# A change to a kernel

A Trainium2 kernel in raw Bass. Each change is traced through the code before it is run; then its result is given, and at the end why.

## The inputs

From the reference program:

~~~python
D_MODEL = 1024
BATCH = 1
SEQ = 512
DEPTH = 2
GRID_W = 64
CTX_LEN = 256
EPS = 1e-6
N_MOD = 6
ATTN_HEADS = 8
ATTN_KV_HEADS = 2
HEAD_DIM = 64
AXIS_DIM = HEAD_DIM // 2
ROPE_THETA = 10000.0
Q_BLOCK = 128
SSM_HEADS = 8
SSM_HEAD_DIM = 64
SSM_D_INNER = SSM_HEADS * SSM_HEAD_DIM
SSM_GROUPS = 2
SSM_STATE = 64
SSM_CONV_W = 3
SSM_CHUNK = 128
SSM_CONV_DIM = SSM_D_INNER + 2 * SSM_GROUPS * SSM_STATE
Q_DIM = ATTN_HEADS * HEAD_DIM
KV_DIM = ATTN_KV_HEADS * HEAD_DIM
IDX_K = Q_DIM
IDX_V = IDX_K + KV_DIM
IDX_Z = IDX_V + KV_DIM
IDX_XBC = IDX_Z + SSM_D_INNER
IDX_DT = IDX_XBC + SSM_CONV_DIM
IN_PROJ_DIM = IDX_DT + 2 * SSM_HEADS
MIX_OUT_DIM = Q_DIM + SSM_D_INNER
SC_CONV_W = 3
FFN_HIDDEN = -(-(8 * D_MODEL) // (3 * 256)) * 256
N_EVEN = (DEPTH + 1) // 2
N_ODD = DEPTH // 2
DEPTH_2 = 1
RWKV_HEADS = 16
RWKV_DIM = RWKV_HEADS * HEAD_DIM
DECAY_LORA = 64
AAA_LORA = 64
GATE_LORA = 160
GN_EPS = HEAD_DIM * 1e-5
DIL_GROUPS = ((128, 1), (512, 4), (2048, 16))
def setup_inputs(seed=0):
    out = dict(first_inputs(seed))
    for name, value in second_inputs(seed + 1).items():
        if name != "x":
            out[name + "_2"] = value
    return out
def setup_inputs(seed=0):
    import zlib
    import numpy as np
    out = dict(_drawn_inputs(seed))
    spreads = {}
    factors = {'ctx': 3.714,
     'hy_q_norm': 8.0,
     'hy_k_norm': 8.0,
     'hy_conv_b': 6.76,
     'hy_d_skip': 7.593,
     'hy_ssm_norm': 3.781,
     'norm_mix_g_2': 4.506,
     'w2_2': 3.586,
     'a0_2': 4.531,
     'k_k_2': 28.87,
     'k_a_2': 3.186,
     'gn_w_2': 39.382,
     'gn_b_2': 42.418,
     'norm_x_g_2': 8.0,
     'norm_mem_g_2': 8.0,
     'norm_ffn_g_2': 15.73,
     'norm_final_g_2': 7.531}
    for name, (base, spread) in spreads.items():
        noise = np.random.default_rng([zlib.crc32(name.encode()), seed]).standard_normal(out[name].shape)
        drawn = base * np.exp(spread * noise) if base else spread * noise
        out[name] = jnp.asarray(drawn.astype(out[name].dtype))
    for name, factor in factors.items():
        out[name] = (out[name] * factor).astype(out[name].dtype)
    return out
~~~

## The kernel

This version passes the check below. Parts that the changes do not touch are left out, as marked.

~~~python
from contextlib import ExitStack
import concourse.bass as bass
import numpy as np
from concourse import mybir
F32 = mybir.dt.float32
F32R = mybir.dt.float32r
ALU = mybir.AluOpType
ACT = mybir.ActivationFunctionType
AXX = mybir.AxisListType.X
AXXY = mybir.AxisListType.XY
ds = bass.ds
P = 128
D = 1024
KD = D // P
T = 512
TC = 256
TA = T + TC
NT, NC, NA = T // P, TC // P, TA // P
# ... lines 19 to 21 left out
HEAD = 64
# ... lines 23 to 27 left out
XBC_TILES = 6
# ... lines 29 to 41 left out
DIL_UNITS = 9
DIL_GROUPS = ((128, 1), (512, 4), (2048, 16))
NG = len(DIL_GROUPS)
HPG = 4
def crossed(u):
    return u < 2 * NG and u % NG == 1
# ... lines 48 to 54 stand in the diff
FT2 = FFN2 // P
U_K, U_V, U_Z, U_X = 2, 5, 6, 10
STEPS = NPAIR * NT
FILLS = ([("z", j, U_Z + j) for j in range(1, NPAIR)] + [(part, j, U_X + j) for j in range(XBC_TILES) for part in ("lat", "ctx")]
# ... lines 59 to 70 left out
XA_UNITS = ([(0, "q", j) for j in range(XH)] + [(0, "k", j) for j in range(XH)] + [(0, "v", j) for j in range(XH)]
# ... lines 72 to 128 left out
class Progress:
    def __init__(self, sem, steps, loop=False):
        self.sem, self.steps, self.n = sem, steps.split(), len(steps.split())
        self.credit, self.at = self.n if loop else 0, 0
    def done(self, step, i=0):
        return i * self.n + (self.credit + self.steps.index(step) + 1)
    def before(self, step, i):
        assert self.credit
        return i * self.n + (self.steps.index(step) + 1)
    def step(self, name):
        assert self.steps[self.at % self.n] == name, (name, self.steps[self.at % self.n])
        self.at += 1
        return 1
class Later:
    def __init__(self, progress):
        self.sem, self.of = progress.sem, progress
    def done(self, step, i=0):
        return i * self.of.n + (self.of.credit + self.of.n + self.of.steps.index(step) + 1)
    def step(self, name):
        return self.of.step(name)
class Ring:
# ... lines 150 to 163 left out
    def arrived(self, name, u, i=0):
        _, land, per, within, n = self.stages[name]
# ... lines 166 to 168 left out
        base, _, _, _, n = self.stages[name]
        return i * (n // SLOTS) + ((base + u) // SLOTS + 1)
    def used(self, name, u, i=0):
        base, _, _, _, n = self.stages[name]
# ... lines 173 to 193 left out
    def __init__(self, prog, name, shifted, parts=False, early=False):
# ... lines 195 to 209 left out
    def __init__(self, prog, name, dve_steps, act_steps=""):
# ... lines 211 to 234 left out
def two_blocks(nc, a, consts_d, bias_d, out):
    ctx = ExitStack()
    with ctx:
# ... lines 238 to 245 left out
        def prog(name, steps, loop=False):
            return Progress(sem(name), steps, loop)
        def cut(tensor, at, *shape):
            n = int(np.prod(shape))
            view = tensor[:, at:at + n]
            if len(shape) == 1:
                return view
            names = "abcd"[:len(shape)]
            return view.rearrange(f"p ({' '.join(names)}) -> p {' '.join(names)}", **{k: v for k, v in zip(names, shape)})
        def part(name, byte, at, *shape):
            tensor = nc.alloc_sbuf_tensor_at(name, [P, int(np.prod(shape))], F32R, offset=byte + 4 * at)
            return cut(tensor, 0, *shape)
        def mid(ap, n):
            return ap.unsqueeze(1).broadcast_to([ap.shape[0], n, ap.shape[1]])
        def last(ap, n):
            return ap.unsqueeze(len(ap.shape)).broadcast_to([*ap.shape, n])
        PS = ctx.enter_context(nc.psum_tensor("PS", [P, 8, BANK], F32))
        bank = [PS[:, b, :] for b in range(8)]
# ... lines 264 to 266 left out
        const, _at = {}, 0
# ... lines 268 to 270 left out
        IDENT, ONES, PAIR_ONES = const["ident"], const["ones"], const["pair_ones"]
# ... lines 272 to 276 left out
        HXF = sb("HXF", KD * TA)
        HX = HXF[:, :].rearrange("p (k t) -> p k t", k=KD)
        XN = cut(HXF, 0, KD, T)
# ... lines 280 to 284 left out
        ROOT, RSTD = ROOTS[:, 0:TA], ROOTS[:, TA:2 * TA]
# ... lines 286 to 307 left out
        ZS = top(NPAIR, T)
        XS = top(XBC_TILES, TA)
        DT = {n: top(2, NA, 8) for n in ("x", "neg", "abs", "e", "u", "l", "corr", "dt", "dta", "acs", "dte", "wdt", "dcy")}
        BIAS_DT, ALOG, SKIPS, SKIP = top(16), top(16), top(8), top(NPAIR)
# ... lines 312 to 317 left out
        QRAW, KT, VT, XB = t_hy(NPAIR, T), t_hy(TA), t_hy(NA, P), t_hy(XBC_TILES, TA + 4)
# ... lines 319 to 321 left out
        KRAW = cut(ARENA, 4 * T, TA)
        ROPE1, ROPE2 = cut(ARENA, 4 * T + TA, T), cut(ARENA, 5 * T + TA, T)
        QSQ, KSQ = cut(ARENA, low + 6528 + KD * TC, NPAIR, T), cut(ARENA, low + 6528 + KD * TC + NPAIR * T, TA)
        AW = cut(ARENA, KD * T + NPAIR * T, AW_SLOTS, D)
        SILU_WIDE = W[:, SLOTS - 1, KD * VDT:KD * VDT + KD * 32].rearrange("p (k n) -> p k n", n=32)
        CONV = [t_hy(TA + 2)] + [XB[:, j, 0:TA + 2] for j in range(XBC_TILES - 1)]
        t_ss = arena(low)
# ... lines 329 to 335 stand in the diff
        row_loads = []
        def row(name, src, r0=0, c0=0):
            n, w = src.shape
            at = COL[name] + r0
            row_loads.append((ROWS[at % P:at % P + n, at // P, c0:c0 + w], src))
# ... lines 341 to 365 left out
        consts_in, rows_in, ctx_in, dt_in, bc_in, stored, rows_clear, mem_in, lead_in, tables_in = (
# ... lines 367 to 424 left out
        cv_dve = prog("cv_dve", " ".join(f"a{j} b{j} c{j}" for j in range(XBC_TILES)))
# ... lines 426 to 435 stand in the diff
        xw_dve = prog("xw_dve", " ".join(f"x{d}{i}" for i in range(NPAIR) for d in range(2)))
        sl_dve = prog("sl_dve", "xdt0 xdt1 m0 df2 m1 df3 "
                      "f_c0 b_c1 f_0 b_3 f_1 b_2 f_2 b_1 f_3 b_0 m2 m3 h0 h1 y gy", loop=True)
# ... lines 439 to 484 left out
        rw_pe, rw_act, rw_dve, rw_pool = (prog(f"rw_{e}", rw_steps[e], loop=True) for e in ("pe", "act", "dve", "pool"))
        go_dve = prog("go_dve", "grs0 grs1 yn yb out", loop=True)
        rz_pe, rz_act, rz_dve, rz_pool = (prog(f"rz_{e}", rz_steps[e]) for e in ("pe", "act", "dve", "pool"))
        dbias_in = [sem(f"dbias_in{e}") for e in range(2)]
        dw_in, dw_used = sem("dw_in"), sem("dw_used")
# ... lines 490 to 497 stand in the diff
        dl_pool = prog("dl_pool", " ".join(f"l{u}" for u in range(2, DIL_UNITS)))
        dl_dve = prog("dl_dve", "b0 max0 " + dil_steps(lambda n: (f"b{n + 1} max{n + 1} " if n + 1 < DIL_STEPS else "") + f"inv{n} p{n}"))
# ... lines 500 to 528 left out
        XNH, XNL = part("XNH", arena_at, 0, KD, T), part("XNL", hxf_at, 0, KD, T)
# ... lines 530 to 535 left out
        CG, VPAD = cut(ARENA, (KD + 8) * T, 2, T), cut(ARENA, (KD + 10) * T, 2, T + 2)
# ... lines 537 to 551 left out
        RQ, GT, DH, ST, YS, YP = t_rw(NT, P), t_rw(NCHUNK, P), t_rw(NCHUNK, HEAD), t_rw(NCHUNK, HEAD), t_rw(T), t_rw(T)
        YC, CSQ, BV = MIXD, RK, KR
# ... lines 554 to 560 stand in the diff
        DL_TURN = (3, 4, 6)
        def score_rows(n):
            return cut(ROOTS, 0, NG, T) if n == DIL_STEPS - 1 else SD[:, n % 3, :, :]
        RWF = part("RWF", w_at, 0, SLOTS, SLOT)
# ... lines 565 to 592 left out
        MN, MEM = cut(ARENA, MN_AT, KD, TC), cut(HXF, KD * T, KD, TC)
        MNH, MNL = part("MNH", arena_at, (5 * KD + 4) * T, KD, TC), part("MNL", arena_at, MN_AT, KD, TC)
        OXH, OXL = part("OXH", arena_at, 0, KD, T), part("OXL", arena_at, KD * T, KD, T)
# ... lines 596 to 607 left out
        def norm_act(act, st, src, sq, tokens, b, dst=None, gain=None, shift=None, ready=None, weight=None, eps=0):
# ... lines 609 to 611 left out
        def norm_act_squares(act, st, src, sq, ready=None, weight=None):
# ... lines 613 to 621 left out
        def norm_act_out(act, st, dst=None, gain=None, shift=None):
            for step in st.act_steps:
# ... lines 624 to 628 left out
                else:
# ... lines 630 to 634 left out
                    normed, hi, _ = st.split
# ... lines 636 to 650 left out
        def scaled_act(act, st, src, dst, gain, sq, ready, weight=None, ks=range(KD)):
# ... lines 652 to 694 left out
        def norm_dve(dve, st, src, dst, tokens, gain=None):
# ... lines 696 to 715 left out
        def unit_product(pe, name, u, i, dst, rhs, kts, start=True, stop=True, width=P, ready=None):
# ... lines 717 to 722 left out
        def split_product(pe, name, u, i, dst, hi, lo, kts, start=True, stop=True, ready=None):
# ... lines 724 to 733 left out
        def split_pair(pe, name, i, dst, st, hi, lo, apart=4):
# ... lines 735 to 759 left out
        def _(sp):
# ... lines 761 to 909 left out
            for u, (half, kind, j) in enumerate(XA_UNITS):
                src = a["xa_wq_2" if kind == "q" else "xa_wkv_2"][0]
# ... lines 912 to 939 left out
        def _(pool):
# ... lines 941 to 944 left out
            for dst, src in row_loads[lead_loads:]:
                nc.gpsimd.dma_start(dst, src).then_inc(rows_in, 16)
            nc.gpsimd.dma_start(BIAS_DT, a["hy_dt_bias"][0].rearrange("d h -> (d h)").partition_broadcast(P)).then_inc(dt_in, 16)
            nc.gpsimd.dma_start(ALOG, a["hy_a_log"][0].rearrange("d h -> (d h)").partition_broadcast(P)).then_inc(dt_in, 16)
# ... lines 949 to 976 stand in the diff
            pool.wait_ge(dn_dve[1].sem, dn_dve[1].done("f3", 1))
            nc.gpsimd.dma_start(x_kept, X.rearrange("p k t -> p (k t)")).then_inc(kept, 16)
            def weight_low(slot, buf, p_act, high, p_pool, step, at=0):
                pool.wait_ge(p_act.sem, p_act.done(high, at))
                for own, high_part, low_part_ in weight_parts(slot, buf):
                    ins = nc.gpsimd.tensor_tensor(low_part_, own, high_part, ALU.subtract)
                ins.then_inc(p_pool.sem, p_pool.step(step))
# ... lines 984 to 1011 left out
            for e in range(2):
                nc.gpsimd.dma_start(DBIAS[:, e, :, :], by_pair[0, e]).then_inc(dbias_in[e], 16)
# ... lines 1014 to 1017 left out
            pool.wait_ge(go_dve.sem, go_dve.done("out", RW_PAIRS - 1))
# ... lines 1019 to 1033 stand in the diff
            pool.wait_ge(kept, 48)
            nc.gpsimd.dma_start(X.rearrange("p k t -> p (k t)"), x_kept).then_inc(kept, 16)
# ... lines 1036 to 1042 left out
        def _(pe):
# ... lines 1044 to 1049 left out
            def turned_in(m):
# ... lines 1051 to 1059 left out
                for n in range(4):
                    src = XTOK0[:, n, m * P:(m + 1) * P] if m < KD else CTOK0[:, n % 2, (2 * (m - KD) + n // 2) * P:][:, 0:P]
# ... lines 1062 to 1165 left out
            def scores(g):
                i, qt = divmod(g, NT)
                if g:
                    pe.wait_ge(at_act.sem, at_act.done(f"exp{g - 1}1"))
                halves = [slice(e * HEAD, (e + 1) * HEAD) for e in range(2)]
                for e, h in enumerate(halves):
                    nc.tensor.matmul(bank[2 * e], QRAW[h, i, qt * P:(qt + 1) * P], KT[h, 0:T], start=True, stop=True)
                for e, h in enumerate(halves):
                    mm = nc.tensor.matmul(bank[2 * e + 1][:, 0:TC], QRAW[h, i, qt * P:(qt + 1) * P], KT[h, T:TA], start=True, stop=True)
                mm.then_inc(at_pe.sem, at_pe.step(f"s{g}"))
# ... lines 1176 to 1230 left out
            def values(i):
                pe.wait_ge(at_act.sem, at_act.done(f"pt{NT * i + NT - 1}1"))
                if i:
                    pe.wait_ge(at_act.sem, at_act.done(f"o{i - 1}"))
                for c in range(NA):
                    for e in range(2):
                        h = slice(e * HEAD, (e + 1) * HEAD)
                        mm = nc.tensor.matmul(bank[6][h, :], VT[:, c, h], PT[:, e, c, :], start=(c == 0), stop=(c == NA - 1))
                    if i == NPAIR - 1 and 2 <= c < NA - 1:
                        wide_block(range(c + 2, c + 3))
                mm.then_inc(at_pe.sem, at_pe.step(f"pv{i}"))
                if i == NPAIR - 1:
                    wide_block(range(KD - 1, KD))
# ... lines 1244 to 1266 left out
            pe.wait_ge(dt_dve.sem, dt_dve.done("dta"))
            flat = lambda x: x.rearrange("p d c h -> p d (c h)")
            for d in range(2):
                mm = nc.tensor.matmul(bank[7][:, d * 48:(d + 1) * 48], const["tri_b" if d else "tri_f"], flat(DT["dta"])[:, d, :],
                                      start=True, stop=True)
            mm.then_inc(ss_pe.sem, ss_pe.step("acs"))
            nc.tensor.matmul(bank[7][:, 96:192], ONES, DT["dta"].rearrange("p d c h -> p (d c h)"),
                                        start=True, stop=True).then_inc(ss_pe.sem, ss_pe.step("tot"))
            pe.wait_ge(cv_act.sem, cv_act.done(f"s{NPAIR - 1}"))
            for c in range(NA):
                if c == 2:
                    block_columns(ADA_LAST)
                for j in range(NPAIR):
                    mm = nc.tensor.transpose(bank[c][:, j * P:(j + 1) * P], XS[:, j, c * P:(c + 1) * P], IDENT)
                mm.then_inc(ss_pe.sem, ss_pe.step(f"tx{c}"))
            for c in range(NA):
                if c == 0:
# ... lines 1284 to 1305 stand in the diff
                mm.then_inc(gn_pe.sem, gn_pe.step(f"ssq{g}"))
            for i in range(NPAIR):
                def mixed(o, ks):
# ... lines 1309 to 1314 stand in the diff
                        mm = nc.tensor.matmul(bank[6 + o], tiles(sl)[:, NPAIR * o + k, :], MIX[:, k, :], start=(k == 0), stop=(k == NPAIR - 1))
                    if ks[-1] == NPAIR - 1:
                        if o == 0:
                            mm.then_inc(sl_pe.sem, sl_pe.step("h0"))
                        else:
                            mm.then_inc(freed[sl], 1)
                def running(q, n=i):
                    signal = rp_pe if q < 2 else sl_pe
                    pe.wait_ge(sl_pool.sem, sl_pool.done(f"d{q}", n))
                    if q < 2:
                        pe.wait_ge(sl_dve.sem, sl_dve.before(f"df{q + 2}", n))
                        pe.wait_ge(sl_act.sem, sl_act.before(f"ea{q + 2}", n))
# ... lines 1327 to 1329 left out
                    nc.tensor.matmul(bank[q % 2], ONES, DIAG[:, q % 2, :, :].rearrange("p c t -> p (c t)"),
                                                start=True, stop=True).then_inc(signal.sem, signal.step(f"f{q}"))
                if i == 0:
# ... lines 1333 to 1338 stand in the diff
                for c in range(NA):
                    mm = nc.tensor.matmul(banks(2, 3)[0:HEAD, c * 2 * P:(c + 1) * 2 * P], BPAIR[:, c, :],
                                          XW[:, c, :, :].rearrange("p d x -> p (d x)"), start=True, stop=True)
                mm.then_inc(sl_pe.sem, sl_pe.step("st"))
# ... lines 1343 to 1345 left out
                pe.wait_ge(sl_dve.sem, sl_dve.before("y", i))
# ... lines 1347 to 1361 left out
                pe.wait_ge(sl_pool.sem, sl_pool.done("ce1", i))
# ... lines 1363 to 1376 left out
                pe.wait_ge(sl_pool.sem, sl_pool.done("ce3", i))
# ... lines 1378 to 1707 left out
            pair_pass(RW_PAIRS - 1, 0, rz_pe, rz_act, rz_dve, rz_pool, False)
# ... lines 1709 to 1715 stand in the diff
                if n == 8:
                    pe.wait_ge(dl_act.sem, dl_act.done(f"u{2 * NG - 1}"))
                for g in range(NG):
                    mm = nc.tensor.matmul(bank[g][:, 0:(qt + 1) * P], own[halves[e ^ crossed(g)], g, qt * P:(qt + 1) * P], own[halves[e ^ crossed(g)], NG + g, 0:(qt + 1) * P], start=True, stop=True)
                mm.then_inc(dl_pe.sem, dl_pe.step(f"s{n}"))
            def turn(n, g):
                if g == 0:
# ... lines 1723 to 1744 stand in the diff
                    if u == 1:
                        pe.wait_ge(dl_act.sem, dl_act.done("e8"))
                        pe.wait_ge(rz_pool.sem, rz_pool.done("l1"))
                    else:
                        pe.wait_ge(dl_act.sem, dl_act.done(f"v{u - 1}" if u > 2 * NG else f"u{u - 1}"))
# ... lines 1750 to 1753 left out
            def memory_turned(m):
                if m:
                    pe.wait_ge(mem_act.sem, mem_act.done(f"e{m - 1}"))
                else:
                    pe.wait_ge(mem_in, 16)
                    pe.wait_ge(dl_act.sem, dl_act.done(f"v{DIL_UNITS - 1}"))
                for n in range(4):
                    c0 = (2 * m + n // 2) * P
                    mm = nc.tensor.transpose(bank[7][:, n * P:(n + 1) * P], MEMTOK[:, n % 2, c0:c0 + P], IDENT)
                mm.then_inc(mem_pe.sem, mem_pe.step(f"t{m}"))
            scores(0)
            fill(1, range(KD))
            scores(1)
# ... lines 1767 to 1774 stand in the diff
                if n in DIL_FILL:
                    fill(DIL_FILL[n], range(0, 3))
                for g in range(NG):
                    turn(n, g)
                    if n in DIL_FILL:
# ... lines 1780 to 1786 stand in the diff
                for n, (hi, lo) in enumerate(paired):
# ... lines 1788 to 1872 left out
            def scores(n):
                half, e, qt = n // 8, n // 4 % 2, n % 4
                if n % 8 == 0:
                    pe.wait_ge(xa_dve.sem, xa_dve.done("q11" if half else "q03"))
                    pe.wait_ge(xa_dve.sem, xa_dve.done("k11" if half else "k03"))
                elif n == 12:
                    pe.wait_ge(xa_dve.sem, xa_dve.done("k13"))
                if n >= 2:
                    pe.wait_ge(xa_act.sem, xa_act.done(f"exp{n - 2}"))
                for f in range(2):
                    mm = nc.tensor.matmul(bank[4 + n % 2][:, 0:TC], QX[half][:, 2 * e + f, qt * P:(qt + 1) * P], KX[half][:, 2 * e + f, :], start=(f == 0), stop=(f == 1))
                mm.then_inc(xa_pe.sem, xa_pe.step(f"s{n}"))
# ... lines 1885 to 1891 left out
            def values(m):
                half, e = divmod(m, 2)
                pe.wait_ge(xa_act.sem, xa_act.done(f"t{4 * m + 3}"))
                pe.wait_ge(xa_act.sem, xa_act.done(f"v{half}1"))
                if m:
                    pe.wait_ge(xa_dve.sem, xa_dve.done(f"o{m - 1}"))
                for f in range(2):
                    for c in range(NC):
                        col0 = (2 * e + f) * P
                        mm = nc.tensor.matmul(bank[2 + f], VX[half][:, c, col0:col0 + P], PX[:, e, c, :], start=(c == 0), stop=(c == NC - 1))
                mm.then_inc(xa_pe.sem, xa_pe.step(f"pv{m}"))
# ... lines 1903 to 1987 left out
        def _(act):
# ... lines 1989 to 2070 left out
            for g in range(STEPS):
                i, qt = divmod(g, NT)
# ... lines 2073 to 2088 left out
                if kind == "lat":
                    act.wait_ge(at_pe.sem, at_pe.done(f"l{j}"))
                    dst, src = XB[:, j, 1:T + 1], bank[7]
                elif kind:
                    act.wait_ge(freed[ring.slot("hy_in", u)], ring.used("hy_in", u))
                    dst, src = (ZS[:, j, :], bank[7]) if kind == "z" else (XB[:, j, T + 3:TA + 3], bank[7][:, 0:TC])
# ... lines 2095 to 2104 left out
                if qt == NT - 1:
                    act.wait_ge(at_pe.sem, at_pe.done(f"pv{i}"))
# ... lines 2107 to 2111 left out
                conv_out(j)
# ... lines 2113 to 2124 stand in the diff
            def group_root(g, b):
                act.wait_ge(gn_pe.sem, gn_pe.done(f"ssq{g}"))
                nc.scalar.activation(GROOT[:, g, :], bank[b], ACT.Sqrt, bias=EPSC[:, 0:1], scale=1.0 / (2 * P)).then_inc(gn_act.sem, gn_act.step(f"root{g}"))
            for i in range(NPAIR):
                for q in range(4):
# ... lines 2130 to 2132 left out
                    if q < 2:
                        act.wait_ge(sl_pool.sem, sl_pool.before(f"ce{q + 2}", i))
# ... lines 2135 to 2171 left out
            def weight_high(slot, buf, p_act, step):
                for own, high_part, _ in weight_parts(slot, buf):
                    ins = nc.scalar.activation(high_part, own, ACT.Copy)
# ... lines 2175 to 2236 left out
            def pair_pass(i, at, p_pe, p_act, p_dve, ahead):
# ... lines 2238 to 2309 left out
                else:
                    nc.scalar.activation(DIL1[:, 0, :], X[:, KD - 1, :], ACT.Copy).then_inc(dl_act.sem, dl_act.step("u0"))
# ... lines 2312 to 2314 left out
            for i in range(RW_PAIRS - 1):
# ... lines 2316 to 2327 stand in the diff
                act.wait_ge(landed[s], ring.arrived("dil", u))
                weight_high(s, "C" if u % 2 else "A", dl_act, f"h{u}")
            act.wait_ge(rz_pe.sem, rz_pe.done("t8"))
            nc.scalar.activation(DIL0[:, 8, :], bank[7], ACT.Copy).then_inc(dl_act.sem, dl_act.step("e8"))
# ... lines 2332 to 2335 left out
            for n in range(DIL_STEPS):
                if n + 1 < DIL_STEPS:
# ... lines 2338 to 2340 left out
                if n in turned_after:
# ... lines 2342 to 2353 stand in the diff
                    if DIL_FILL[n] + 2 < DIL_UNITS:
                        dilated_high(DIL_FILL[n] + 2)
# ... lines 2356 to 2359 left out
            for step, hi, x in merge_parts:
                if step == "a0":
                    head_pair(1)
                    act.wait_ge(dl_act.sem, dl_act.done("o1"))
# ... lines 2364 to 2394 left out
            def head_out(m):
                act.wait_ge(xa_pe.sem, xa_pe.done(f"pv{m}"))
                ins = nc.scalar.activation(OXH[:, 2 * m:2 * m + 2, :], PS[:, 2:4, :], ACT.Copy)
                ins.then_inc(xa_act.sem, xa_act.step(f"o{m}"))
            exps(0)
            for n in range(XA_STEPS):
                e, qt = n // 4 % 2, n % 4
# ... lines 2402 to 2433 left out
        def _(dve):
# ... lines 2435 to 2531 left out
            for b in range(2):
                ins = nc.vector.tensor_copy(VT[:, 3 * b:3 * b + 3, :], value_dt(b)[:, :, 0:P])
            ins.then_inc(hy_dve.sem, hy_dve.step("v"))
            dve.wait_ge(dt_in, 48)
            for b in range(2):
                for d in range(2):
                    ins = nc.vector.tensor_tensor(DT["x"][:, d, 3 * b:3 * b + 3, :], value_dt(b)[:, :, P + d * 8:P + (d + 1) * 8],
# ... lines 2539 to 2553 left out
            def convolution(j):
                dve.wait_ge(at_act.sem, at_act.done(f"e{4 + 2 * j}"))
                out_ = CONV[j]
                for w, step in enumerate("abc"):
                    src, wcol = XB[:, j, w:w + TA + 2], col("conv_w", w * XBC_TILES + j)
                    if w == 0:
                        if j > 1:
                            dve.wait_ge(cv_dve.sem, cv_dve.done(f"c{j - 1}"))
                        ins = nc.vector.tensor_scalar(out_, src, wcol, None, ALU.mult)
                    else:
                        dve.wait_ge(cv_dve.sem, cv_dve.done(f"{'abc'[w - 1]}{j}"))
                        ins = nc.vector.scalar_tensor_tensor(out_, src, wcol, out_, ALU.mult, ALU.add)
# ... lines 2566 to 2615 left out
            for d in range(2):
                ins = nc.vector.scalar_tensor_tensor(DT["dta"][:, d, :, :], DT["dt"][:, d, :, :], -1.0, mid(ALOG[:, d * 8:(d + 1) * 8], NA),
                                                     ALU.mult, ALU.mult)
            ins.then_inc(dt_dve.sem, dt_dve.step("dta"))
            dve.wait_ge(dt_dve.sem, dt_dve.done("dta"))
            dve.wait_ge(ss_pe.sem, ss_pe.done("tot"))
            nc.vector.tensor_copy(fl("acs"), bank[7][:, 0:96]).then_inc(dt_dve.sem, dt_dve.step("acs"))
            dve.wait_ge(dt_dve.sem, dt_dve.done("acs"))
            ts(fl("neg"), fl("acs"), -1.0, None, ALU.mult).then_inc(dt_dve.sem, dt_dve.step("less"))
# ... lines 2625 to 2642 stand in the diff
                nc.vector.reciprocal(GRSTD[:, g, :], GROOT[:, g, :]).then_inc(gn_dve.sem, gn_dve.step(f"rstd{g}"))
# ... lines 2644 to 2648 left out
            def weighted_tokens(n):
                xt = XTOK[:, :, n * P:(n + 1) * P].rearrange("p c (e x) -> p c e x", e=2)
                for d in range(2):
                    tt(XW[:, :, d, :].rearrange("p c (e x) -> p c e x", e=2), xt, last(DT["wdt"][:, d, 0:NA, 2 * n:2 * n + 2], HEAD),
                       ALU.mult).then_inc(xw_dve.sem, xw_dve.step(f"x{d}{n}"))
            for i in range(NPAIR):
                pair = lambda n, d, c0, c1: last(DT[n][:, d, c0:c1, ds(i * 2, 2)], HEAD)
                xt = XTOK[:, :, ds(i * P, P)].rearrange("p c (e x) -> p c e x", e=2)
# ... lines 2657 to 2662 stand in the diff
                    dve.wait_ge(summed.sem, summed.done(f"f{q}", n))
                    tt(DIFF[:, q % 2, :].rearrange("p (c t) -> p c t", t=P), bank[q % 2].rearrange("p (c t) -> p c t", t=P),
                       DT["acs"][:, d, 0:NT, ds(n * 2 + e, 1)].broadcast_to([P, NT, P]), ALU.min).then_inc(signal.sem, signal.step(f"df{q}"))
                def decayed(q):
                    d = q // 2
                    dve.wait_ge(sl_act.sem, sl_act.done(f"l{q}", i))
                    tt(MSSD[:, q, :, :], DIFF[:, q % 2, :].rearrange("p (c t) -> p c t", t=P),
                                   CBM[:, ds(i // 2, 1), d, :, :].rearrange("p a c t -> p (a c) t"), ALU.mult).then_inc(sl_dve.sem, sl_dve.step(f"m{q}"))
# ... lines 2671 to 2679 left out
                def state(step, d, dst, src, c, before=None):
                    if src is not None:
                        dve.wait_ge(sl_dve.sem, sl_dve.done(before, i))
                    for e in range(2):
                        h = slice(e * HEAD, (e + 1) * HEAD)
                        own = banks(2, 3)[0:HEAD, (2 * c + d) * P:(2 * c + d + 1) * P][:, h]
                        if src is None:
                            ins = nc.vector.tensor_copy(HT[0:HEAD, d, dst, h], own)
                        else:
                            ins = nc.vector.scalar_tensor_tensor(HT[0:HEAD, d, dst, h], HT[0:HEAD, d, src, h], DT["dcy"][0:HEAD, d, c, ds(i * 2 + e, 1)],
# ... lines 2690 to 2899 left out
                tt(decayed_a[:, :, :, 1:CHUNK], two(NK)[:, :, :, 1:CHUNK], two(E1)[:, :, :, 0:CHUNK - 1], ALU.mult).then_inc(p_dve.sem, p_dve.step("at"))
# ... lines 2901 to 3011 left out
            pair_pass(final, (rw_act, final - 1, lambda step: go_dve.done(step, final - 1)), 0, rz_pe, rz_act, rz_dve, False)
# ... lines 3013 to 3024 stand in the diff
                    dve.wait_ge(dl_pe.sem, dl_pe.done(f"t{n - 3}{NG - 1}"))
                stt(own(n), PS[:, 0:NG, 0:w], HEAD ** -0.5, DBIAS[:, e, :, T - w:T], ALU.mult, ALU.add).then_inc(dl_dve.sem, dl_dve.step(f"b{n}"))
            def row_max(n):
                at = n % 8
                dve.wait_ge(dl_dve.sem, dl_dve.done(f"b{n}"))
                nc.vector.tensor_reduce(NEGMAX2[:, at:at + 1], own(n), AXXY, ALU.max, negate=True).then_inc(dl_dve.sem, dl_dve.step(f"max{n}"))
# ... lines 3031 to 3062 left out
            for u in range(2):
# ... lines 3064 to 3070 stand in the diff
            nc.vector.reciprocal(XROOT, XROOT).then_inc(one_dve.sem, one_dve.step("rstd"))
# ... lines 3072 to 3089 left out
            for o in range(KD):
# ... lines 3091 to 3101 left out
                for step in mem_turn(o):
                    k = int(step[1:])
                    if step.startswith("n"):
                        ins = stt(MN[:, k, :], MEM[:, k, :], col("norm_mem2", k), RSTD[:, 0:TC], ALU.mult, ALU.mult)
                    else:
                        dve.wait_ge(norm_mem2.act.sem, norm_mem2.act.done(f"hi{k}"))
                        ins = tt(MNL[:, k, :], MN[:, k, :], MNH[:, k, :], ALU.subtract)
                    ins.then_inc(norm_mem2.dve.sem, norm_mem2.dve.step(step))
            def query(u):
                half, _, j = XA_UNITS[u]
# ... lines 3112 to 3114 left out
            def key(u):
                half, _, j = XA_UNITS[u]
# ... lines 3117 to 3207 left out
~~~

## The check

Each version is built for the chip and then run in the instruction-level simulator with its race detector on. The run must end, and the outputs must be finite and agree with the reference within bounds. A version can fail by a data race, a semaphore race, a deadlock, NaN or inf, wrong values, a read of memory that it has not written, or a refusal by the build. The simulator fills memory that was never written with NaN and refuses most reads of bytes that still belong to an earlier tile.

## Change 1, to the kernel above

~~~diff
--- before.py
+++ after.py
@@ -48,7 +48,9 @@
 def dil_arrived(u):
     return sum(64 if crossed(v) else 32 for v in range(u + 1))
 DIL_STEPS = 16
-DIL_FILL = {0: 2, 1: 3, 2: 4, 3: 5, 5: 6, 7: 7, 9: 8}
+def dil_step(n):
+    return n // 8, n % 2, n // 2 % 4
+DIL_FILL = {0: 2, 1: 3, 2: 4, 3: 5, 4: 6, 6: 7, 8: 8}
 DIL_MEM = {11: 0, 12: 1, 13: 2, 14: 3}
 XH = 4
 FFN2 = 4096
@@ -329,7 +331,7 @@
         BTOK, CBM, XDT, XW = t_ss(NA, P), t_ss(2, 2, NT, P), t_ss(2, NT, P), t_ss(NA, 2, P)
         DIAG, DIFF, MSSD, CE = t_ss(2, NT, P), t_ss(2, T), t_ss(4, NT, P), t_ss(4, T)
         HT, EACS, BPAIR, YSSD = t_ss(2, NT, P), t_ss(2, T), t_ss(NA, HEAD), t_ss(T)
-        XTOK, BC0 = cut(HXF, 0, NA, T), cut(HXF, NA * T, 2, 2, TA)
+        XTOK, BC0 = cut(HXF, 0, NA, T), cut(HXF, NA * T, 2, TA)
         XN_SQ, CX_SQ = HX[:, :, 0:T], HX[:, :, T:TA]
         t_gn = arena(26624)
         GSQ, GROOT, GRSTD = t_gn(NPAIR, T), t_gn(2, T), t_gn(2, T)
@@ -426,10 +428,10 @@
         cv_act = prog("cv_act", " ".join(f"s{j}" for j in range(XBC_TILES)))
         dt_dve = prog("dt_dve", "skip wide neg abs u d r ru corr pos sp dt dta acs less tot wdt")
         dt_act = prog("dt_act", "aexp e l dte dcy")
-        ss_pe = prog("ss_pe", "acs tot " + " ".join(f"tx{c}" for c in range(NA)) + " tb0 tb1 cb0 cb1")
-        ss_act = prog("ss_act", "tx0 tx2 tx4 tb0 tb1")
-        ss_dve = prog("ss_dve", "tx1 tx3 tx5 cb0 cb1")
-        sl_pool = prog("sl_pool", "b d0 d1 d2 d3 ce0 ce1 ce2 ce3", loop=True)
+        ss_pe = prog("ss_pe", "acs tot " + " ".join(f"tx{c}" for c in range(NA)) + " tb0 tb1 cb")
+        ss_act = prog("ss_act", "tx0 tx2 tb0 tb1")
+        ss_dve = prog("ss_dve", "tx1 tx3 tx5 tx4 cb0 cb1")
+        sl_pool = prog("sl_pool", "d0 d1 b d2 d3 ce0 ce1 ce2 ce3", loop=True)
         sl_pe = prog("sl_pe", "st f2 f3 h0 y", loop=True)
         rp_pe, rp_dve = prog("rp_pe", "f0 f1", loop=True), prog("rp_dve", "df0 df1", loop=True)
         sl_act = prog("sl_act", "ea0 l0 ea1 l1 ea2 l2 ea3 l3", loop=True)
@@ -490,8 +492,8 @@
         dil_steps = lambda names: " ".join(names(n) for n in range(DIL_STEPS))
         dil_turns = lambda n: " ".join(f"t{n}{g}" for g in range(NG))
         turned_after = {n + 1: u for n, u in DIL_FILL.items() if u >= 2 * NG}
-        dl_pe = prog("dl_pe", "s0 s1 " + dil_steps(lambda n: (f"s{n + 2} " if n + 3 < DIL_STEPS else "") + (f"s{n + 3} " if n + 4 == DIL_STEPS else "") + (f"pv{n // 4 - 1} " if n and n % 4 == 0 else "")
-                                                   + (f"v{turned_after[n]} " if n in turned_after else "") + dil_turns(n)) + " pv3")
+        dl_pe = prog("dl_pe", "s0 s1 " + dil_steps(lambda n: (f"s{n + 2} " if n + 3 < DIL_STEPS else "") + (f"pv{n // 2 - 1} " if n and n % 2 == 0 else "") + (f"s{n + 3} " if n + 4 == DIL_STEPS else "")
+                                                   + (f"v{turned_after[n]} " if n in turned_after else "") + dil_turns(n)) + f" pv{DIL_STEPS // 2 - 1}")
         dl_act = prog("dl_act", "u0 e8 h2 exp0 u1 h3 " + dil_steps(lambda n: (f"exp{n + 1} " if n + 1 < DIL_STEPS else "") + ("o0 " if n == 8 else "")
                                                                 + (f"v{turned_after[n]} " if n in turned_after else "") + dil_turns(n)
                                                                 + (f" u{DIL_FILL[n]}" + (f" h{DIL_FILL[n] + 2}" if DIL_FILL[n] + 2 < DIL_UNITS else "") if n in DIL_FILL else "")) + " o1")
@@ -554,7 +556,7 @@
         LORA = NK, BB, RK
         DIL0 = t_rw(DIL_UNITS, T)
         t_dl = arena(KD * T)
-        YA, DBIAS, SD, PTD, DIL1 = t_dl(2, T), t_dl(2, NG, T), t_dl(3, NG, T), t_dl(NG, NT, T), t_dl(DIL_UNITS, T)
+        YA, DBIAS, SD, PTD, DIL1 = t_dl(2, T), t_dl(2, NG, T), t_dl(3, NG, T), t_dl(4, NG, NT, P), t_dl(DIL_UNITS, T)
         MEMTOK = t_dl(NC, D)
         assert KD * T + 2 * T + 5 * NG * T + NG * NT * T + DIL_UNITS * T + NC * D <= NARENA - DIL_UNITS * T
         DIL = (DIL0, DIL1)
@@ -949,28 +951,34 @@
             nc.gpsimd.dma_start(SKIPS, a["hy_d_skip"][0].partition_broadcast(P)).then_inc(dt_in, 16)
             pool.wait_ge(at_pe.sem, at_pe.done(f"pv{NPAIR - 1}"))
             pool.wait_ge(cv_act.sem, cv_act.done(f"s{XBC_TILES - 1}"))
-            for part in range(2):
-                for g in range(2):
-                    nc.gpsimd.dma_start(BC0[0:HEAD, part, g, :], XS[g * HEAD:(g + 1) * HEAD, 4 + part, :]).then_inc(bc_in, 16)
             pool.wait_ge(dt_dve.sem, dt_dve.done("dta"))
-            pool.wait_ge(ss_act.sem, ss_act.done("tb1"))
             for i in range(NPAIR):
+                def decay_rows(q, n=i):
+                    d, e = divmod(q, 2)
+                    if q < 2:
+                        pool.wait_ge(sl_pe.sem, sl_pe.before(f"f{q + 2}", n))
+                    else:
+                        pool.wait_ge(rp_pe.sem, rp_pe.done(f"f{q - 2}", n))
+                    nc.gpsimd.tensor_tensor(
+                        DIAG[:, q % 2, :, :], mid(const["tri_b" if d else "tri_f"], NT),
+                        DT["dta"][:, d, 0:NT, ds(n * 2 + e, 1)].broadcast_to([P, NT, P]), ALU.mult).then_inc(sl_pool.sem, sl_pool.step(f"d{q}"))
+                decay_rows(0)
+                decay_rows(1)
+                if i == 0:
+                    for g in range(2):
+                        nc.gpsimd.dma_start(BC0[0:HEAD, g, :], XS[g * HEAD:(g + 1) * HEAD, 5, :]).then_inc(bc_in, 16)
+                    pool.wait_ge(ss_act.sem, ss_act.done("tb1"))
                 pool.wait_ge(sl_pe.sem, sl_pe.before("st", i))
                 nc.gpsimd.tensor_copy(BPAIR, BTOK[:, :, ds((i // 2) * HEAD, HEAD)]).then_inc(sl_pool.sem, sl_pool.step("b"))
-                for q in range(4):
-                    d, e = divmod(q, 2)
-                    if q < 2:
-                        pool.wait_ge(sl_pe.sem, sl_pe.before(f"f{q + 2}", i))
-                    else:
-                        pool.wait_ge(rp_pe.sem, rp_pe.done(f"f{q - 2}", i))
-                    nc.gpsimd.tensor_tensor(
-                        DIAG[:, q % 2, :, :], mid(const["tri_b" if d else "tri_f"], NT),
-                        DT["dta"][:, d, 0:NT, ds(i * 2 + e, 1)].broadcast_to([P, NT, P]), ALU.mult).then_inc(sl_pool.sem, sl_pool.step(f"d{q}"))
+                decay_rows(2)
+                decay_rows(3)
                 pool.wait_ge(sl_pe.sem, sl_pe.before("y", i))
+                if i == 0:
+                    pool.wait_ge(bc_in, 32)
                 for q in range(4):
                     pool.wait_ge(sl_act.sem, sl_act.done(f"ea{q}", i))
                     nc.gpsimd.tensor_tensor(
-                        CE[0:HEAD, q, :], BC0[0:HEAD, 1, ds(i // 2, 1), 0:T].rearrange("p a t -> p (a t)"), EACS[0:HEAD, q % 2, :],
+                        CE[0:HEAD, q, :], BC0[0:HEAD, ds(i // 2, 1), 0:T].rearrange("p a t -> p (a t)"), EACS[0:HEAD, q % 2, :],
                         ALU.mult).then_inc(sl_pool.sem, sl_pool.step(f"ce{q}"))
             for st in (norm_ffn[0], norm_sc, norm_ffn[1], norm_mix2):
                 scaled_pool(pool, st, SQ_MIX2)
@@ -1019,15 +1027,14 @@
             nc.gpsimd.dma_start(MEMTOK, a["mem_2"][0].rearrange("(n p) d -> p n d", p=P)).then_inc(mem_in, 16)
             def dilated_low(u):
                 weight_low(ring.slot("dil", u), "C" if u % 2 else "A", dl_act, f"h{u}", dl_pool, f"l{u}")
-            for u in range(2, 7):
+            for u in range(2, 8):
                 dilated_low(u)
-            pool.wait_ge(dl_dve.sem, dl_dve.done("b3"))
+            pool.wait_ge(dl_dve.sem, dl_dve.done("b6"))
             nc.gpsimd.dma_start(DBIAS[:, 0, :, :], by_pair[1, 0]).then_inc(dbias_in[0], 16)
-            dilated_low(7)
             pool.wait_ge(dl_dve.sem, dl_dve.done("b7"))
             nc.gpsimd.dma_start(DBIAS[:, 1, :, :], by_pair[1, 1]).then_inc(dbias_in[1], 16)
             dilated_low(8)
-            pool.wait_ge(dl_pe.sem, dl_pe.done("pv1"))
+            pool.wait_ge(dl_pe.sem, dl_pe.done("pv3"))
             pool.wait_ge(kept, 32)
             nc.gpsimd.dma_start(XROOT, root_kept).then_inc(kept, 16)
             pool.wait_ge(mp_dve.sem, mp_dve.done(f"y{KD - 1}"))
@@ -1284,22 +1291,20 @@
                     pe.wait_ge(cv_act.sem, cv_act.done(f"s{NPAIR}"))
                     pe.wait_ge(blocks_dve.sem, blocks_dve.done(f"b{len(ADA_BLOCKS) - 1}"))
                 if c == 4:
-                    pe.wait_ge(ss_act.sem, ss_act.done("tx0"))
-                mm = nc.tensor.transpose(bank[6 if c < 4 else 0][:, (c % 4) * P:(c % 4 + 1) * P], XS[:, 4, c * P:(c + 1) * P], IDENT)
+                    pe.wait_ge(ss_dve.sem, ss_dve.done("tx3"))
+                dst = bank[6 if c < 4 else 3][:, c % 4 * P:(c % 4 + 1) * P]
+                mm = nc.tensor.transpose(dst, XS[:, 4, c * P:(c + 1) * P], IDENT)
                 if c in (3, 5):
                     mm.then_inc(ss_pe.sem, ss_pe.step(f"tb{c // 4}"))
-            pe.wait_ge(bc_in, 64)
-            for g in range(2):
-                before = ss_act if g else ss_dve
-                pe.wait_ge(before.sem, before.done(f"tx{1 + g}"))
-                for c in range(NT):
-                    t = slice(c * P, (c + 1) * P)
-                    mm = nc.tensor.matmul(bank[1 + g][:, t], BC0[0:HEAD, 0, g, t], BC0[0:HEAD, 1, g, t], start=True, stop=True)
-                mm.then_inc(ss_pe.sem, ss_pe.step(f"cb{g}"))
-            pe.wait_ge(ss_dve.sem, ss_dve.done("tx3"))
-            pe.wait_ge(dt_act.sem, dt_act.done("dcy"))
-            pe.wait_ge(ss_act.sem, ss_act.done("tb1"))
-            pe.wait_ge(ss_dve.sem, ss_dve.done("cb1"))
+            pe.wait_ge(cv_act.sem, cv_act.done("s5"))
+            pe.wait_ge(ss_dve.sem, ss_dve.done("tx4"))
+            for c in range(NT):
+                t = slice(c * P, (c + 1) * P)
+                for g in range(2):
+                    h = slice(g * HEAD, (g + 1) * HEAD)
+                    mm = nc.tensor.matmul(bank[4 + g][:, t], XS[h, 4, t], XS[h, 5, t], start=True, stop=True)
+            mm.then_inc(ss_pe.sem, ss_pe.step("cb"))
+            pe.wait_ge(ss_act.sem, ss_act.done("tx0"))
             def group_squares(g, dst):
                 for j in range(2):
                     mm = nc.tensor.matmul(dst, ONES, GSQ[:, 2 * g + j, :], start=(j == 0), stop=(j == 1))
@@ -1309,6 +1314,9 @@
                     sl = ring.slot("hy_mix", i)
                     if ks[0] == 0:
                         pe.wait_ge(sl_dve.sem, sl_dve.before(f"h{o}", i))
+                        if i == 0:
+                            done = dt_act.done("dcy") if o else ss_act.done("tb0")
+                            pe.wait_ge((dt_act if o else ss_act).sem, done)
                         if o == 0:
                             pe.wait_ge(landed[sl], ring.arrived("hy_mix", i))
                     for k in ks:
@@ -1333,6 +1341,8 @@
                     running(0)
                     running(1)
                 mixed(0, range(0, 1))
+                if i == 0:
+                    pe.wait_ge(ss_act.sem, ss_act.done("tx2"))
                 pe.wait_ge(xw_dve.sem, xw_dve.done(f"x1{i}"))
                 pe.wait_ge(sl_pool.sem, sl_pool.done("b", i))
                 pe.wait_ge(sl_dve.sem, sl_dve.before("b_0", i))
@@ -1709,7 +1719,7 @@
             pe.wait_ge(rz_dve.sem, rz_dve.done("yc"))
             pe.wait_ge(rz_act.sem, rz_act.done("groot"))
             def scores(n):
-                half, e, qt = n // 8, n // 4 % 2, n % 4
+                half, e, qt = dil_step(n)
                 own = DIL[half]
                 if n:
                     pe.wait_ge(dl_dve.sem, dl_dve.done(f"b{n - 1}"))
@@ -1723,22 +1733,21 @@
                     pe.wait_ge(dl_dve.sem, dl_dve.done(f"p{n}"))
                 if n:
                     pe.wait_ge(dl_act.sem, dl_act.done(f"t{n - 1}{g}"))
-                for c in range(n % 4 + 1):
+                for c in range(dil_step(n)[2] + 1):
                     mm = nc.tensor.transpose(bank[DL_TURN[g]][:, c * P:(c + 1) * P], score_rows(n)[:, g, c * P:(c + 1) * P], IDENT)
                 mm.then_inc(dl_pe.sem, dl_pe.step(f"t{n}{g}"))
-            def values(n, last_scores=False):
-                half, e = divmod(n, 2)
-                pe.wait_ge(dl_act.sem, dl_act.done(f"t{4 * n + 3}{NG - 1}"))
-                if half:
+            def values(m):
+                half, qt = divmod(m, NT)
+                pe.wait_ge(dl_act.sem, dl_act.done(f"t{2 * m + 1}{NG - 1}"))
+                if m == NT:
                     pe.wait_ge(dl_act.sem, dl_act.done("o0"))
                     pe.wait_ge(dl_act.sem, dl_act.done(f"v{DIL_UNITS - 1}"))
-                for c in range(NT):
+                for c in range(qt + 1):
                     for g in range(NG):
-                        mm = nc.tensor.matmul(bank[5][halves[e], c * P:T], DIL[half][:, 2 * NG + g, c * P + e * HEAD:c * P + (e + 1) * HEAD], PTD[:, g, c, c * P:T],
-                                              start=(c == 0 and g == 0), stop=(c == NT - 1 and g == NG - 1))
-                    if last_scores and c == 0:
-                        scores(DIL_STEPS - 1)
-                mm.then_inc(dl_pe.sem, dl_pe.step(f"pv{n}"))
+                        for e, h in enumerate(halves):
+                            mm = nc.tensor.matmul(bank[5][h, qt * P:(qt + 1) * P], DIL[half][:, 2 * NG + g, c * P + e * HEAD:c * P + (e + 1) * HEAD], PTD[:, m % 2 * 2 + e, g, c, :],
+                                                  start=(c == 0 and g == 0), stop=(c == qt and g == NG - 1))
+                mm.then_inc(dl_pe.sem, dl_pe.step(f"pv{m}"))
             def fill(u, ks):
                 s = ring.slot("dil", u)
                 if ks[0] == 0:
@@ -1767,8 +1776,10 @@
             for n in range(DIL_STEPS):
                 if n + 3 < DIL_STEPS:
                     scores(n + 2)
-                if n and n % 4 == 0:
-                    values(n // 4 - 1, n + 4 == DIL_STEPS)
+                if n and n % 2 == 0:
+                    values(n // 2 - 1)
+                if n + 4 == DIL_STEPS:
+                    scores(n + 3)
                 if n in turned_after:
                     pe.wait_ge(dl_act.sem, dl_act.done(f"u{turned_after[n]}"))
                     value_turns(DIL1, turned_after[n]).then_inc(dl_pe.sem, dl_pe.step(f"v{turned_after[n]}"))
@@ -1780,7 +1791,7 @@
                         fill(DIL_FILL[n], (range(3, 5), range(5, 7), range(7, KD))[g])
                     elif n in DIL_MEM and g == 0:
                         memory_turned(DIL_MEM[n])
-            values(3)
+            values(DIL_STEPS // 2 - 1)
             xn2_hi = lambda k: XN2H[:, k, :]
             paired = ((xn_hi, xn_lo), (xn_hi, xn_lo), (lambda k: YRH[:, k, :], lambda k: YRL[:, k, :]))
             for o in range(KD):
@@ -2113,12 +2124,13 @@
             act.wait_ge(dt_dve.sem, dt_dve.done("tot"))
             nc.scalar.activation(act_flat("dte"), act_flat("corr"), ACT.Exp).then_inc(dt_act.sem, dt_act.step("dte"))
             nc.scalar.activation(act_flat("dcy"), bank[7][:, 96:192], ACT.Exp).then_inc(dt_act.sem, dt_act.step("dcy"))
-            for c in range(0, NA, 2):
+            for c in (0, 2):
                 act.wait_ge(ss_pe.sem, ss_pe.done(f"tx{c}"))
                 nc.scalar.activation(XTOK[:, c, :], bank[c], ACT.Copy).then_inc(ss_act.sem, ss_act.step(f"tx{c}"))
-            for n, (b, w) in enumerate(((6, 4), (0, 2))):
+            for n, src in enumerate((bank[6], bank[3][:, 0:2 * P])):
+                w = src.shape[1] // P
                 act.wait_ge(ss_pe.sem, ss_pe.done(f"tb{n}"))
-                nc.scalar.activation(BTOK[:, 4 * n:4 * n + w, :], bank[b][:, 0:w * P].rearrange("p (c t) -> p c t", t=P), ACT.Copy).then_inc(ss_act.sem, ss_act.step(f"tb{n}"))
+                nc.scalar.activation(BTOK[:, 4 * n:4 * n + w, :], src.rearrange("p (c t) -> p c t", t=P), ACT.Copy).then_inc(ss_act.sem, ss_act.step(f"tb{n}"))
             def group_square(j):
                 act.wait_ge(sl_dve.sem, sl_dve.done("gy", j))
                 nc.scalar.activation(GSQ[:, j, :], MIX[:, NPAIR + j, :], ACT.Square).then_inc(gn_act.sem, gn_act.step(f"sq{j}"))
@@ -2316,12 +2328,12 @@
                 pair_pass(i, i, rw_pe, rw_act, rw_dve, True)
             pair_pass(RW_PAIRS - 1, 0, rz_pe, rz_act, rz_dve, False)
             def exps(n):
-                at, w = n % 8, (n % 4 + 1) * P
+                at, w = n % 8, (dil_step(n)[2] + 1) * P
                 act.wait_ge(dl_dve.sem, dl_dve.done(f"max{n}"))
                 nc.scalar.activation(score_rows(n)[:, :, 0:w], score_rows(n)[:, :, 0:w], ACT.Exp, bias=NEGMAX2[:, at:at + 1],
                                                  accum_out=ROWSUM2[:, at:at + 1]).then_inc(dl_act.sem, dl_act.step(f"exp{n}"))
             def head_pair(half):
-                act.wait_ge(dl_pe.sem, dl_pe.done(f"pv{2 * half + 1}"))
+                act.wait_ge(dl_pe.sem, dl_pe.done(f"pv{NT * half + NT - 1}"))
                 nc.scalar.activation(YA[:, half, :], bank[5], ACT.Copy).then_inc(dl_act.sem, dl_act.step(f"o{half}"))
             def dilated_high(u):
                 s = ring.slot("dil", u)
@@ -2342,12 +2354,12 @@
                     u = turned_after[n]
                     act.wait_ge(dl_pe.sem, dl_pe.done(f"v{u}"))
                     nc.scalar.activation(DIL1[:, u, :], bank[7], ACT.Copy).then_inc(dl_act.sem, dl_act.step(f"v{u}"))
-                qt = n % 4
+                _, e, qt = dil_step(n)
                 for g in range(NG):
-                    if n and qt == 0 and g == 0:
-                        act.wait_ge(dl_pe.sem, dl_pe.done(f"pv{n // 4 - 1}"))
+                    if n >= 4 and e == 0 and g == 0:
+                        act.wait_ge(dl_pe.sem, dl_pe.done(f"pv{n // 2 - 2}"))
                     act.wait_ge(dl_pe.sem, dl_pe.done(f"t{n}{g}"))
-                    nc.scalar.activation(PTD[:, g, 0:qt + 1, qt * P:(qt + 1) * P],
+                    nc.scalar.activation(PTD[:, n // 2 % 2 * 2 + e, g, 0:qt + 1, :],
                                                      bank[DL_TURN[g]][:, 0:(qt + 1) * P].rearrange("p (c t) -> p c t", t=P), ACT.Copy).then_inc(dl_act.sem, dl_act.step(f"t{n}{g}"))
                 if n in DIL_FILL:
                     filled(DIL_FILL[n])
@@ -2625,18 +2637,14 @@
             tt(fl("corr"), bank[7][:, 96:192], fl("acs"), ALU.subtract).then_inc(dt_dve.sem, dt_dve.step("tot"))
             dve.wait_ge(dt_dve.sem, dt_dve.done("tot"))
             block_mod(ADA_LAST)
-            for c in range(1, NA, 2):
+            for c in (1, 3, 5, 4):
                 dve.wait_ge(ss_pe.sem, ss_pe.done(f"tx{c}"))
                 nc.vector.tensor_copy(XTOK[:, c, :], bank[c]).then_inc(ss_dve.sem, ss_dve.step(f"tx{c}"))
-            for g in range(2):
-                dve.wait_ge(ss_pe.sem, ss_pe.done(f"cb{g}"))
-                for d in range(2):
-                    ins = tt(CBM[:, g, d, :, :], bank[1 + g].rearrange("p (c t) -> p c t", t=P), mid(const["tri_b" if d else "tri_f"], NT), ALU.mult)
-                ins.then_inc(ss_dve.sem, ss_dve.step(f"cb{g}"))
             dve.wait_ge(dt_act.sem, dt_act.done("dcy"))
             tt(fl("wdt"), fl("dt"), fl("dte"), ALU.mult).then_inc(dt_dve.sem, dt_dve.step("wdt"))
             dve.wait_ge(dt_dve.sem, dt_dve.done("wdt"))
-            dve.wait_ge(ss_act.sem, ss_act.done("tx4"))
+            dve.wait_ge(ss_act.sem, ss_act.done("tx2"))
+            dve.wait_ge(ss_dve.sem, ss_dve.done("tx4"))
             dve.wait_ge(blocks_dve.sem, blocks_dve.done(f"b{len(ADA_BLOCKS) - 1}"))
             def group_factor(g):
                 dve.wait_ge(gn_act.sem, gn_act.done(f"root{g}"))
@@ -2657,6 +2665,12 @@
                 dve.wait_ge(sl_pe.sem, sl_pe.before("y", i))
                 if i == 0:
                     weighted_tokens(0)
+                    dve.wait_ge(ss_pe.sem, ss_pe.done("cb"))
+                    for g in range(2):
+                        for d in range(2):
+                            ins = tt(CBM[:, g, d, :, :], bank[4 + g].rearrange("p (c t) -> p c t", t=P), mid(const["tri_b" if d else "tri_f"], NT), ALU.mult)
+                        ins.then_inc(ss_dve.sem, ss_dve.step(f"cb{g}"))
+                    dve.wait_ge(ss_dve.sem, ss_dve.done("cb1"))
                 def diff(q, n=i):
                     d, e = divmod(q, 2)
                     summed, signal = (rp_pe, rp_dve) if q < 2 else (sl_pe, sl_dve)
@@ -3013,12 +3027,13 @@
             group_half(0, rz_act, 0)
             group_half(1, rz_act, 0)
             group_out(final, lambda step: go_dve.done(step, final))
-            own = lambda n: score_rows(n)[:, :, 0:(n % 4 + 1) * P]
+            own = lambda n: score_rows(n)[:, :, 0:(dil_step(n)[2] + 1) * P]
             def biased(n):
-                half, e, w = n // 8, n // 4 % 2, (n % 4 + 1) * P
+                half, e, qt = dil_step(n)
+                w = (qt + 1) * P
                 if n == 0:
                     dve.wait_ge(go_dve.sem, go_dve.done("out", RW_PAIRS - 1))
-                if n % 4 == 0:
+                if n % 8 < 2:
                     dve.wait_ge(dbias_in[e], 16 * (half + 1))
                 dve.wait_ge(dl_pe.sem, dl_pe.done(f"s{n}"))
                 if 3 <= n < DIL_STEPS - 1:
@@ -3064,7 +3079,7 @@
                 merge_split(u)
             for (step, hi, x), lo in zip(merge_parts, merge_lows):
                 if step == "y5":
-                    dve.wait_ge(dl_pe.sem, dl_pe.done("pv3"))
+                    dve.wait_ge(dl_pe.sem, dl_pe.done(f"pv{DIL_STEPS // 2 - 1}"))
                 dve.wait_ge(mp_act.sem, mp_act.done(step))
                 tt(lo, x, hi, ALU.subtract).then_inc(mp_dve.sem, mp_dve.step(step))
             dve.wait_ge(kept, 48)
~~~

### Trace

1. Hunks in order.
- `dil_step(n)` gives half, e = n % 2, qt = n // 2 % 4; `DIL_FILL` moves units 6, 7, 8 to steps 4, 6, 8.
- `BC0` shrinks to `(2, TA)` in `HXF`.
- Step lists: `ss_pe` has one `cb`; `ss_act` is `tx0 tx2 tb0 tb1`; `ss_dve` is `tx1 tx3 tx5 tx4 cb0 cb1`; `sl_pool` starts `d0 d1 b`.
- `dl_pe` now carries pv0 to pv7; `PTD` becomes `(4, NG, NT, P)`.
- Pool: two `BC0` DMAs, later; `decay_rows` for q = 0, 1 before the wait on `tb1`; `bc_in` 32. The Pool dilated lows and `DBIAS` reloads move.
- PE: `tb1` goes to bank 3, `cb` to banks 4 and 5 straight from `XS`; several waits go, and three come under `i == 0`. Dilated `values(m)` runs per query tile.
- ACT: `XTOK` copies for 0 and 2; `tb1` read from bank 3; `exps`, `head_pair`, `PTD` re-indexed.
- DVE: `XTOK` copies 1, 3, 5, 4; the `CBM` products move into the loop at `i == 0`, after `weighted_tokens(0)`; `biased` re-indexed.

2. Dilated step order. `turned_after` becomes {5: 6, 7: 7, 9: 8}. PE at n = 0 issues s2; n = 2 issues s4 then `values(0)`; n = 8 issues s10 and `values(3)`; n = 12 issues s14, `values(5)`, s15. The string gives `s14 pv5 s15` at n = 12, n = 13 issues no s, and `pv7` ends it. Code and list agree.

3. `PTD`. Its size is 4·3·4·128 = 6144, against the old 3·4·512 = 6144, so the arena assert holds. ACT writes slot `n // 2 % 2 * 2 + e`; PE reads `m % 2 * 2 + e` with m = n // 2. Is a slot rewritten before it is read? At n = 4, slot 0 was read by `values(0)`; `if n >= 4 and e == 0` waits pv0. At n = 14 it waits pv5, the reader of slots 2 and 3. For e = 1 the wait was already passed on ACT's queue. The reader waits `t{2m+1}2`, and ACT copies both heads before that. Closed.

4. Bank 5 accumulation. Group (qt, e) writes partitions of half e, columns qt·128 to qt·128 + 127. Its `start` clears bits over the whole bank on its two quadrants, as the Trainium skill's PSUM page says. Earlier columns on those quadrants are finished groups and keep their data; the two heads use different quadrants. `values(4)` waits `o0`, and ACT's o0 waits pv3, which PE issues at n = 8, earlier than `values(4)` at n = 10. No cycle there.

5. `DBIAS` and Pool. Half 0 uses e = 0 at n = 0, 2, 4, 6, so the reload after b6 is right; e = 1 ends at b7. `biased(8)` and `biased(9)` wait 32, under `n % 8 < 2`. `dilated_low(7)` needs h7, issued after ACT's step 3 (unit 5 fills there). The l8 step follows b7, and fill 8 is at n = 8. The order l2 to l8 matches `dl_pool`. This holds together.

6. `BC0` and `XTOK`. `XTOK` takes 6·512 = 3072 words and `BC0` 2·768 = 1536, inside `HXF` at 6144. The DMA follows `cv_act` s5, so `XS` unit 5 is written. The first CE read is behind `pool.wait_ge(bc_in, 32)`, two DMAs of 16. Part 0 has no reader left, since `cb` reads `XS[h, 4, t]`. Both operands start at partition 0 or 64, and the two g use different row tiles and different banks, 4 and 5, so the row-tile rule is kept.

7. Earlier `DIAG` writes. The Pool now writes `DIAG` without waiting on `tb1`. Whether the range overlaps `AW` depends on `low`, which is left out. Open, no weight given.

8. Bank hand-over in the `ss` part. Bank 3: tx3 is copied by DVE, PE waits `tx3` at c == 4, then writes `tb1`. Banks 4 and 5: PE waits `ss_dve` `tx4`, and the order `tx1 tx3 tx5 tx4` puts tx5 earlier. Bank 0: the wait on `ss_act` tx0 precedes `running(0)`. Bank 1: tx1 precedes tx4. Bank 6: the wait on tb0 in `mixed`. Bank 7: the wait on `dcy`, with ACT having waited `dt_dve` tot. These close.

9. The `st` matmuls. They write `banks(2, 3)[0:HEAD, c * 2 * P:(c + 1) * 2 * P]` for c = 0 to 5, columns 0 to 1535. That is three banks of 512, so `banks(2, 3)` is three banks from bank 2: banks 2, 3, 4. For c = 4 and 5 the columns 1024 to 1535 are bank 4, partitions 0 to 63. Bank 4 now holds the `cb` product of g = 0, which DVE must read first. Which wait covers that read?

10. PE's program from `cb` to `st` at i = 0: wait `ss_act` tx0; `running(0)`, `running(1)`; `mixed(0, range(0, 1))`; wait `ss_act` tx2; wait `xw_dve` x10; wait `sl_pool` b; wait `sl_dve.before("b_0", 0)`; then `st`. Only three lines of `running` are left out there.
- x10 comes from `weighted_tokens(0)`, which DVE runs *before* `dve.wait_ge(ss_pe.sem, ss_pe.done("cb"))` and the four `CBM` products. It promises nothing about them.
- `b` follows d0, d1, the DMAs and `tb1`; no `cb` step stands behind it.
- `before("b_0", 0)` is 16, and the credit of this loop program is 22 steps. The credit stands for a previous trip, so it can be met before any step of trip 0, and the `CBM` products increment `ss_dve`, not `sl_dve`.
- tx2 is bank 2, read by ACT.

The removed lines included `pe.wait_ge(ss_dve.sem, ss_dve.done("cb1"))`. Its only replacement is DVE's own wait on `cb1`, which holds DVE and not PE.

11. Does timing or a queue order it? PE and DVE are separate engines, ordered only by semaphores. DVE ends x10, then reads `bank[4 + g]` for g = 0, d = 0 and d = 1, 512 columns each. PE is released at about x10 and reaches c = 4 after four 256-column products. The `st` writes to bank 4 and the DVE reads of bank 4 share quadrants 0 and 1. Both a write-after-read fault and a bank collision, of the kind the Trainium skill's PSUM page warns of, follow. In the old code `cb` sat in banks 1 and 2, and PE waited `cb1` before `running`.

12. Weighing. The dilated rework, `PTD`, `bc_in` and the step lists hold on the printed lines. The `DIAG` question stays open on unseen lines. The firm fault is bank 4: `st` of pair 0 writes it with no wait reaching DVE's `CBM` reads of g = 0. That is unordered on every schedule, so the race detector is expected to report it before any output is compared. The forecast is a data race.

Verdict before the run: it fails with a data race (chance of passing: 10 in 100).

### Result

The version failed with a data race.

~~~text
PsumBankConflict: PSUM bank conflict (core 0): PE WRITE(PS) and the earlier DVE READ(PS) both use PSUM bank 4, partitions 0-31, and nothing orders them: the earlier instruction is DVE instruction #301 and engine PE is only synchronized with DVE instructions through #299.
Prior Instruction I-15824 : DVE TensorTensor out=[dt.float32@ARENA_set+13324:[[31296, 128], [1, 512]]] in=[dt.float32@PS_set+2048:[[4096, 128], [1, 512]], dt.float32@CONST_set+640:[[3208, 128], [0, 4], [1, 128]]] op=AluOpType.mult  update:S[ss_dve]++1
Current Instruction I-2782 :  PE Matmult out=[dt.float32@PS_set+2048:[[4096, 64], [1, 256]]] in=[dt.float32@ARENA_set+16908:[[31296, 128], [1, 256]], dt.float32@ARENA_set+25868:[[31296, 128], [1, 64]]] start_tensor_calc=True stop_tensor_calc=True tile_size=(128, 64) tile_position=(0, 0) 
~~~

## Trying a fix

Steps 9 to 11 found this fault. DVE #301, reading `PS_set+2048`, is the `CBM` product of g = 0, d = 1; the PE write there is `st` at c = 4. PE needs `cb1` before `st`, which covers banks 4 and 5 and leaves `running` early.

~~~diff
--- before.py
+++ after.py
@@ -1344,4 +1344,5 @@
                 if i == 0:
                     pe.wait_ge(ss_act.sem, ss_act.done("tx2"))
+                    pe.wait_ge(ss_dve.sem, ss_dve.done("cb1"))
                 pe.wait_ge(xw_dve.sem, xw_dve.done(f"x1{i}"))
                 pe.wait_ge(sl_pool.sem, sl_pool.done("b", i))
~~~

With `cb1` awaited, all four `CBM` reads precede `st` and every later PE write to banks 4 and 5. No cycle shows: DVE needs PE's `cb`, issued earlier, and the trip-0 wait on `y` is met by credit. No step count changes. The remaining risk is a hidden fault in the dilated rework or in left-out lines, which the first run may not have reached; the printed lines hold there. Chance of passing: 80 in 100.

The patched version passed the check.

The pass confirms that waiting for `cb1` ahead of `st` closes the conflict; the patched version was not run on a chip. It is a cure. "PE needs `cb1`" is stricter than bank 4 asks: `cb0`, issued on the last g = 0 read, frees it. The patch gives up the overlap of the bank 2 and 3 products with the `CBM` reads. No printed line shows a second place to mend.

## Why change 1 failed

The rule comes from the message and the Trainium skill's PSUM page: two engines may not access one bank and quadrant at once, and a TensorE write meeting a VectorE read there raises `PSUM_COLLISION` and can spoil the read. Before the change, the deleted PE wait on `cb1` protected these reads, and `cb` lay in banks 1 and 2, of which `st` covers only bank 2. A chip is open to harm (not run).

The trace in hindsight. The forecast was right. Steps 9 and 10 decided it, and both hold. Recounted: 6 chunks of 256 columns make 1536; `b_0` is step 16 of 22; the four products for c = 0 to 3 come before bank 4. Step 10 rested partly on three left-out lines of `running`; the message shows that no wait in them that PE passes before this `st` orders the `CBM` reads. Step 7's `DIAG` doubt is settled as far as the simulator goes, since the patched version leaves those lines alone and passes. The trace named no second fault, and the runs showed none.

To carry over. When a product moves to another PSUM bank or a PE wait on its reader is deleted, count every bank that later matmuls cover, wide multi-bank views included. Where one covers the product's bank and quadrants, check that its write is ordered after the reader's last read, by a direct wait or through a chain of waits over other engines.
